# A change to a kernel

A Trainium2 kernel in raw Bass. Each change is traced through the code before it is run; then its result is given, and at the end why.

## The inputs

From the reference program:

~~~python
D_MODEL = 2048
BATCH = 1
SEQ = 256
DEPTH = 1
MIX_WIDTH = D_MODEL
DIFF_WIDTH = MIX_WIDTH // 2
MLA_WIDTH = MIX_WIDTH - DIFF_WIDTH
DH_DIFF = 64
DV_DIFF = 2 * DH_DIFF
H_DIFF = DIFF_WIDTH // DV_DIFF
QK_NOPE = 128
QK_ROPE = 64
QK_HEAD = QK_NOPE + QK_ROPE
V_MLA = 128
H_MLA = MLA_WIDTH // V_MLA
Q_LORA = 512
KV_LORA = 256
ROPE_THETA = 10000.0
D_FF = ((8 * D_MODEL + 3 * 256 - 1) // (3 * 256)) * 256
REL_BUCKETS = 32
REL_MAX_DIST = 128
Q_BLOCK = 128
EPS = 1e-6
Q_DIFF_COLS = H_DIFF * 2 * DH_DIFF
K_DIFF_COLS = H_DIFF * 2 * DH_DIFF
V_DIFF_COLS = H_DIFF * DV_DIFF
IN_COLS = Q_DIFF_COLS + K_DIFF_COLS + V_DIFF_COLS + Q_LORA + KV_LORA + QK_ROPE
N_MEM = 256
BRANCH_W = 1024
N_BRANCH = 3
CHUNK = 128
SG_GROUPS = 8
SG_GROUP_W = BRANCH_W // SG_GROUPS
SSM_GROUP_W = 16
SSM_GROUPS = BRANCH_W // SSM_GROUP_W
SSM_STATE = 64
XA_HEADS = 4
XA_HEAD_DIM = BRANCH_W // XA_HEADS
N_IN = 7 * BRANCH_W + N_BRANCH * D_MODEL
DT_MIN = 1e-3
DT_MAX = 1e-1
EIG_CLIP = 1e-4
def setup_inputs(seed=0):
    out = dict(first_inputs(seed))
    for name, value in second_inputs(seed + 1).items():
        if name != "x":
            out[name + "_2"] = value
    return out
def setup_inputs(seed=0):
    import zlib
    import numpy as np
    out = dict(_drawn_inputs(seed))
    spreads = {}
    factors = {'g_norm1': 8.0,
     'g_q_diff': 8.0,
     'g_k_diff': 8.0,
     'lambda_vecs': 8.0,
     'g_subln': 23.774,
     'g_q_a': 8.0,
     'g_kv_a': 8.0,
     'g_q_mla': 8.0,
     'g_k_mla': 8.0,
     'g_norm2': 7.068,
     'mem_norm_g_2': 41.711,
     'sg_ln_g_2': 42.456,
     'sg_ln_b_2': 64.0,
     'ssm_a_re_2': 64.0,
     'ssm_a_im_2': 26.352,
     'ssm_log_dt_2': 27.616,
     'ssm_b_re_2': 35.032,
     'ssm_b_im_2': 37.008,
     'ssm_c_re_2': 36.416,
     'ssm_c_im_2': 37.72,
     'glu_w_2': 27.0,
     'glu_b_2': 64.0,
     'pre_norm_g_2': 4.963,
     'post_norm_g_2': 8.0,
     'sg_w_2': 2.723,
     'sg_b_2': 8.0,
     'ssm_d_2': 8.0}
    for name, (base, spread) in spreads.items():
        noise = np.random.default_rng([zlib.crc32(name.encode()), seed]).standard_normal(out[name].shape)
        drawn = base * np.exp(spread * noise) if base else spread * noise
        out[name] = __import__('jax').numpy.asarray(drawn.astype(out[name].dtype))
    for name, factor in factors.items():
        out[name] = (out[name] * factor).astype(out[name].dtype)
    return out
~~~

## The kernel

This version passes the check below. Parts that the changes do not touch are left out, as marked.

~~~python
from contextlib import ExitStack, contextmanager
import numpy as np
import concourse.bass as bass
from concourse import mybir
F32 = mybir.dt.float32
F32R = mybir.dt.float32r
ALU = mybir.AluOpType
ACT = mybir.ActivationFunctionType
AXX = mybir.AxisListType.X
P = 128
SEQ = 256
TT = SEQ // P
D = 2048
KD = D // P
W = 512
# ... lines 16 to 19 left out
BW = 1024
IN2 = 7 * BW + 3 * D
SLOTS = 4
# ... lines 23 to 30 left out
ROWS = {}
# ... lines 32 to 38 left out
WIDE_ROWS = {"c": "c", "g_norm1": "g_norm1", "g_norm2": "g_norm2", "mem_g": "mem_norm_g_2", "pre_g": "pre_norm_g_2"}
ROW_DMAS = len(ROWS) - len(WIDE_ROWS) + 2
SMALL_DMAS = 8
S0 = "gggg"
S1 = "gagagaga"
A8 = "aaaaaaaa"
G8 = "gggggggg"
# ... lines 46 to 51 left out
PARTS6 = ["gb"] * 6 + ["g"] * 2
QUARTERS = 4
TAU = 64
# ... lines 55 to 60 stand in the diff
          "a0", "a1", "a2", "a3", "read2", "x0", "x1", "x2", "x3", "read3", "y00", "y01", "y10", "y11", "b0", "b1", "b2", "b3",
          "m0", "m1", "m2", "m3", "m4", "m5", "m6", "m7"])
TILE = {name: k for k, name in enumerate(TILES)}
LINKS = {('act', 'diff'): 2, ('dve', 'diff'): 8, ('dve', 'mla'): 4, ('pool', 'diff'): 2}
class Place:
    SERIES = ("raw", "ring", "fold", "unit", "block", "chunk", "ada", "head", "norm", "tanh", "high", "link")
    def __init__(self, engine, name, link):
        self.engine, self.name, self.sem = engine, name, link
# ... lines 69 to 75 left out
    def slot(self, series, slots):
        assert self.i is None or self.per.get(series, 0) % slots == 0
        return self.n[series] % slots
    def behind(self, start, u):
        return start + u - self.n["unit"]
    def landed(self):
        v = 16 * (self.n["raw"] // SLOTS + 1)
        return v if self.i is None else self.i * (16 * self.per["raw"] // SLOTS) + v
# ... lines 84 to 88 left out
    def loop(self, key, count, **per):
        if self.sem is not None:
            per["link"] = LINKS.get((self.name, key), 0)
        before = dict(self.n)
# ... lines 93 to 96 left out
        for s in self.SERIES:
            if s == "link" and self.n[s] - before[s] != per.get(s, 0):
                raise AssertionError(("LINK", self.name, key, self.n[s] - before[s]))
            assert self.n[s] - before[s] == per.get(s, 0), (self.name, key, s, self.n[s] - before[s])
            self.n[s] = before[s] + count * per.get(s, 0)
def build(nc, t, out):
    ctx = ExitStack()
    with ctx:
        def sb(name, shape, dt=F32, stack=ctx):
            return stack.enter_context(nc.sbuf_tensor(name, shape, dt))
        def sem(name):
            return ctx.enter_context(nc.semaphore(name))
        raw = sb("raw", [P, SLOTS, 2, W])
        w_hi = sb("w_hi", [P, SLOTS, 2, W], F32R)
        w_lo = sb("w_lo", [P, SLOTS, 2, W], F32R)
# ... lines 112 to 139 left out
        part_sums = sb("part_sums", [P, TT, 4])
# ... lines 141 to 146 left out
        with ExitStack() as ph:
            x_tok = sb("x_tok", [P, TT, D], stack=ph)
            m_tok = sb("m_tok", [P, TT, D], stack=ph)
            ring = sb("ring", [P, RING, AW], stack=ph)
            k_tok = sb("k_tok", [P, TT, BW], stack=ph)
# ... lines 152 to 176 left out
            lg = sb("lg", [P, 2, 2, W], stack=ph)
            bias_t = sb("bias_t", [P, HD, TT, SEQ], stack=ph)
        scaled_mla = lg[:, :, 1, 0:2 * P].rearrange("p s (a n) -> p s a n", a=TT)
# ... lines 180 to 188 stand in the diff
            y_x = y_ax[:, 2048:4096].rearrange("p (a n) -> p a n", a=TT)
            x1_back = y_ax[:, :].rearrange("p (a n) -> p a n", a=TT)
            uT = sb("uT", [P, 8, SEQ], stack=ph)
# ... lines 192 to 200 left out
            with ExitStack() as q:
                prep = sb("prep", [P, 8 * BW], stack=q)
# ... lines 203 to 213 left out
            with ExitStack() as q:
                m_hi = sb("m_hi", [P, KD, SEQ], F32R, stack=q)
            st = sb("st", [P, 2 * D], stack=ph)
# ... lines 217 to 227 stand in the diff
        psum = ctx.enter_context(nc.psum_tensor("psum", [P, 8, W], F32))
        line_dram = nc.dram_tensor("rel_line", (HD, P, W), F32, kind="Internal").ap()
        x1_dram = nc.dram_tensor("x1_kept", (P, TT * D), F32, kind="Internal").ap()
        landed = [sem(f"landed{i}") for i in range(SLOTS)]
        ring_landed = [sem(f"ring_landed{i}") for i in range(RING)]
        ring_used = sem("ring_used")
        raw_used, hi_ready, units_multiplied = sem("raw_used"), sem("hi_ready"), sem("units_multiplied")
# ... lines 235 to 243 left out
        rows_in, mem_in, x_in, small_in, gate_b_in = (sem(n) for n in ("rows_in", "mem_in", "x_in", "small_in", "gate_b_in"))
        consts_set, c_tanh = sem("consts_set"), sem("c_tanh")
        mem_scaled, x_scaled, comb_set = sem("mem_scaled"), sem("x_scaled"), sem("comb_set")
        line_summed, line_set, line_out, bias_in = (sem(n) for n in ("line_summed", "line_set", "line_out", "bias_in"))
# ... lines 248 to 252 left out
        head_out, head_scaled, head_oT, head_high, head_done = (sem("head_" + n) for n in ("out", "scaled", "oT", "high", "done"))
        latent_copied, latent_squared, pe_ready = sem("latent_copied"), sem("latent_squared"), sem("pe_ready")
        x1_in, x1_set, xn_set, x1_out, x1_block, x1_squared = (sem(n) for n in ("x1_in", "x1_set", "xn_set", "x1_out", "x1_block", "x1_squared"))
        hidden_set = sem("hidden_set")
        ssm_in, sgw_in, sgw_masked, parts_set, ln_in, side_in, pe_in = (
            sem(n) for n in ("ssm_in", "sgw_in", "sgw_masked", "parts_set", "ln_in", "side_in", "pe_in"))
# ... lines 259 to 265 left out
        merged_set, post_in, x1_back_in, out_squared, out_set, stored = (
            sem(n) for n in ("merged_set", "post_in", "x1_back_in", "out_squared", "out_set", "stored"))
# ... lines 268 to 275 left out
        def _(sp):
# ... lines 277 to 280 left out
            def load(seg, src=None):
                for kind in seg:
# ... lines 283 to 290 left out
                    s = pl.slot("raw", SLOTS)
# ... lines 292 to 304 left out
            load(G8, ["xa_wv", 0, W, W])
# ... lines 306 to 308 left out
            for b in range(3):
                load("gaga" if b < 2 else "gg", ["w_q_b", 0, b * W, W])
# ... lines 311 to 335 left out
            for part in (3, 1, 0, 2, 5, 4, 6):
                for b in range(2):
                    load(S0 + S0, ["w_in_2", 0, part * BW + b * W, W])
            for b in range(4):
                load(S0 + S0, ["w_in_2", 0, 7 * BW + b * W, W])
                load(S0, ["w_branch", 0, b * W, W])
            with pl.loop("branch2", 4, raw=12) as i:
                load(S0 + S0, ["w_in_2", 0, i * W + (7 * BW + 2 * D), W])
# ... lines 344 to 346 left out
            with pl.loop("branch1", 4, raw=12) as i:
                load(S0 + S0, ["w_in_2", 0, i * W + (7 * BW + D), W])
# ... lines 349 to 352 left out
            for a in range(TT):
                for h in range(2):
                    sp.wait_ge(out_set, 2 * a + h + 1)
                    sp.dma_start(tok_view(out)[:, a, h * BW:(h + 1) * BW], out_t[:, a, h * BW:(h + 1) * BW]).then_inc(stored, 16)
            sp.wait_ge(stored, 16 * 2 * TT)
        @block.tensor
        def _(pe):
            pl = Place(pe, "pe", None)
            pe.sem_inc(units_multiplied, SLOTS)
            pe.sem_inc(raw_used, SLOTS)
# ... lines 363 to 369 left out
            def turn(srcs, rows=P):
                bank = 4 + pl.slot("chunk", 2)
                pe.wait_ge(chunks_taken, pl.at("chunk", 1))
                for j, src in enumerate(srcs):
# ... lines 374 to 380 left out
            def operand_ready():
                pe.wait_ge(chunks_taken, pl.at("chunk", 2))
            def banks_free():
                operand_ready()
# ... lines 385 to 387 left out
            def begin(hi, lo, tile, units, width=W):
                state.update(hi=hi, lo=lo, tile=tile, u=0, units=units, width=width)
            def multiply(seg):
                for kind in seg:
                    if kind != "g":
                        pl.step("fold")
                        pl.step("ring" if kind == "b" else "raw")
                        continue
                    pl.step("raw")
                    b, u, units, width = pl.slot("block", 2), state["u"], state["units"], state["width"]
                    if u == 0:
                        pe.wait_ge(pair_taken[b], pl.at("block", 0) // 2 + 1 if pl.i is None else taken_value(b))
                    pe.wait_ge(raw_used, pl.at("raw", SLOTS))
                    s = pl.slot("unit", SLOTS)
                    for a in range(TT):
                        for kk in range(2):
                            k = state["tile"] + 2 * u + kk
                            cut = slice(a * P, (a + 1) * P)
                            for n, (x, w) in enumerate(((state["hi"], w_hi), (state["lo"], w_hi), (state["hi"], w_lo))):
                                last = pe.matmul(pair(b)[:, a, 0:width], x[:, k, cut], w[:, s, kk, 0:width],
                                                 start=(u == 0 and kk == 0 and n == 0),
                                                 stop=(u == units - 1 and kk == 1 and n == 2))
                    last.then_inc(units_multiplied, 1)
                    pl.step("unit")
                    state["u"] += 1
                    if state["u"] == units:
                        pl.step("block")
            def taken_value(b):
                return pl.i * (pl.per["block"] // 2) + (pl.n["block"] // 2 + 1)
            def sum_ada():
# ... lines 418 to 422 left out
                else:
                    pe.wait_ge(raw_used, pl.at("raw", SLOTS))
# ... lines 425 to 434 left out
            def turn_and_multiply(x, kinds, ready=None):
# ... lines 436 to 452 left out
                for u in range(8):
                    pe.wait_ge(chunks_taken, 2 + before + u + 1)
                    multiply(kinds[u] if isinstance(kinds, list) else kinds)
# ... lines 456 to 460 left out
            pe.wait_ge(rows_in, 16 * ROW_DMAS)
# ... lines 462 to 465 left out
            multiply("b" * KD)
# ... lines 467 to 469 left out
            operand_ready()
            for m in range(3):
                begin(x_hi, x_lo, 0, 8)
                multiply(B2)
                sum_ada()
                if m == 1:
# ... lines 476 to 478 left out
                    for j, k in enumerate((18, 8, 13, 20, 21)):
# ... lines 480 to 482 left out
            begin(x_hi, x_lo, 0, 8)
            multiply(G8)
# ... lines 485 to 488 left out
            for b in range(1, 8):
                begin(x_hi, x_lo, 0, 8, W if b < 7 else IN1 - 7 * W)
                multiply(B6)
# ... lines 492 to 496 left out
            def turn_weights(s, wgt, done, h):
                pe.wait_ge(done, h)
# ... lines 499 to 542 left out
            multiply(A8)
# ... lines 544 to 548 left out
            for b in range(3):
                begin(c_hi, c_lo, 0, 2)
                multiply("gaga" if b < 2 else "gg")
            for b in range(4):
                begin(c_hi, c_lo, 4, 1)
                multiply("ga")
            sum_ada()
            banks_free()
            def begin_mla(ahead):
# ... lines 558 to 565 left out
                for s in range(2):
# ... lines 567 to 569 left out
                    for a in range(TT):
                        to = psum[:, 4 * s + 2, a * SEQ:(a + 1) * SEQ]
                        pe.matmul(to, stT[:, s, 0, a * P:(a + 1) * P], stT[:, s, 0, SEQ:2 * SEQ], start=True, stop=False)
                        last = pe.matmul(to, stT[0:64, s, 1, a * P:(a + 1) * P], stT[0:64, s, 1, SEQ:2 * SEQ],
# ... lines 574 to 589 left out
            for b in range(4):
                begin(x_hi, x_lo, 0, 8)
                multiply(D_LATE if b in (0, 2) else D_EVEN)
                if b % 2:
                    sum_ada()
            def turn_hidden(n):
                pe.wait_ge(hidden_set, n)
                turn_all(hid, 4)
            def ffn_body(seg, n=None, last=False):
                begin(x_hi, x_lo, 0, 8)
                multiply(seg)
                multiply(seg)
                if n is not None:
                    turn_hidden(n)
                if last:
                    sum_ada()
                begin(x_hi, x_lo, 0, 8)
                multiply(S0 + S0)
            turn_and_multiply(xn, "ga", lambda u: pe.wait_ge(xn_set, 2 if u < 2 else 4))
            begin(x_hi, x_lo, 0, 8)
            multiply(S0 + S0)
            for b in range(1, 4):
# ... lines 612 to 627 stand in the diff
                if n >= 2:
                    pe.wait_ge(tile_free[n % 2], n // 2)
                return psum[:, 4 + n % 2, :]
            def turned_tile(name, srcs):
                to = tile(name)
                for j, src in enumerate(srcs):
                    last = pe.transpose(to[:, j * P:(j + 1) * P], src, ident[:, :])
# ... lines 635 to 637 left out
            def up_to(u):
                while pl.n["unit"] - first < u:
                    at = pl.n["unit"] - first
                    if at < 0:
                        if (at + DOWN2) % 10 == 0:
                            begin(f_hi, f_lo, 0, 10)
                    elif at >= F_END:
                        if (at - F_END) % 8 == 0:
                            begin(m_hi, m_lo, 0, 8)
                    elif at < XG_END:
                        if at % 8 == 0:
                            begin(x_hi, x_lo, 0, 8)
                    elif BR2_END <= at < GLU_END:
                        if at % 4 == 0:
                            begin(yb_hi, yb_lo, 0, 4)
                    else:
                        c = (at - (XG_END if at < BR2_END else GLU_END)) % 12
                        if c == 0:
                            begin(x_hi, x_lo, 0, 8)
                        elif c == 8:
                            begin(yo_hi, yo_lo, 0, 4)
                    multiply("g")
# ... lines 660 to 670 left out
            def read(k):
                pe.wait_ge(states_set, k + 1)
                to = tile(f"read{k}")
                for f in range(2):
                    for ri in range(2):
                        for q in range(4):
                            rows = slice(32 * q, 32 * q + 32)
                            last = pe.matmul(to[rows, f * SEQ:(f + 1) * SEQ], cT[:, ri, 2 * k + f, rows],
                                             states[:, :, ri, 4 * f + q, :], start=(ri == 0), stop=(ri == 1), skip_group_check=True)
                last.then_inc(tile_full, 1)
            def gate_z(k):
                to = tile(f"z{k}")
                for g in (2 * k, 2 * k + 1):
                    last = pe.matmul(to[:, g % 2 * 256:g % 2 * 256 + 256], sgT[:, g, :], y_x[:, :, g * P:(g + 1) * P],
# ... lines 685 to 689 left out
            def score(h):
                pe.wait_ge(q_turned, h + 1)
                to = tile(f"s{h}")
                for a in range(TT):
                    for j in range(2):
                        last = pe.matmul(to[:, a * SEQ:(a + 1) * SEQ], q_T[:, h % 2, j * SEQ + a * P:j * SEQ + (a + 1) * P],
# ... lines 696 to 700 left out
            def weigh_x(h):
                pe.wait_ge(x_wT_set, h + 1)
                to = tile(f"o{h}")
                for i in range(TT):
                    for kt in range(2):
                        last = pe.matmul(to[:, i * 256:(i + 1) * 256], x_wT[:, h % 2, kt * SEQ + i * P:kt * SEQ + (i + 1) * P],
                                         mem_v[:, kt, h * 256:(h + 1) * 256], start=(kt == 0), stop=(kt == 1))
                last.then_inc(tile_full, 1)
# ... lines 709 to 714 stand in the diff
                    turn_x(2 * b - 2 + j)
            up_to(4)
            turn_x(6)
# ... lines 718 to 722 left out
            operand_ready()
# ... lines 724 to 729 left out
            for at, name, wide in ((20, "B", wide_b), (24, "C", wide_c)):
# ... lines 731 to 735 left out
            for k in range(2):
                turned_tile(f"G{k}", [sgw[:, 4 * k + j, :] for j in range(4)])
# ... lines 738 to 814 left out
            pe.wait_ge(tile_free[0], TILE["x1"] // 2 + 1)
# ... lines 816 to 852 left out
        def _(act):
# ... lines 854 to 861 left out
            def split(seg, width=W):
                for kind in seg:
                    if kind == "g":
                        s, r = pl.slot("unit", SLOTS), pl.slot("raw", SLOTS)
                        act.wait_ge(landed[r], pl.landed())
                        act.wait_ge(units_multiplied, pl.at("unit", 1))
                        act.activation(w_hi[:, s, :, 0:width], raw[:, r, :, 0:width], ACT.Copy).then_inc(hi_ready, 1)
                        pl.step("unit")
                    pl.step("raw")
# ... lines 871 to 896 left out
            def all_multiplied():
                act.wait_ge(units_multiplied, pl.at("unit", SLOTS))
            def copy_out(dst, beyond, width=W):
                p = pl.slot("block", 2)
                act.wait_ge(units_multiplied, pl.at("unit", SLOTS - beyond))
# ... lines 902 to 906 left out
            def tanh_out(dst, beyond):
                p = pl.slot("block", 2)
                act.wait_ge(units_multiplied, pl.at("unit", SLOTS - beyond))
# ... lines 910 to 912 left out
            def mean_square(x, junk, slot):
                for a in range(TT):
                    last = act.activation(junk[a], x[:, a, :], ACT.Square, accum_out=stats[:, slot, a:a + 1])
# ... lines 916 to 934 left out
            split(G8)
# ... lines 936 to 939 left out
            split(S0)
            copy_out(k_tok[:, :, 0:W], 4)
            split(S0 + S0)
            copy_out(mem_v[:, :, 0:W], 4)
            split(S0 + S0)
            copy_out(k_tok[:, :, W:2 * W], 4)
            split(S0)
# ... lines 947 to 952 left out
            for b in range(1, 8):
                width = W if b < 7 else IN1 - 7 * W
                split(S0, width)
                copy_out(proj[:, :, (b - 1) * W:b * W], 4)
                split(S0, width)
# ... lines 958 to 960 left out
            act.wait_ge(line_out, 16)
            for slot, lo, hi in ((3, 3072, 3584), (4, 3584, 3840)):
                for a in range(TT):
                    last = act.activation(squares[:, a, 0:hi - lo], proj[:, a, lo:hi], ACT.Square, accum_out=stats[:, slot, a:a + 1])
# ... lines 965 to 968 left out
            for a in range(TT):
                act.activation(squares[:, a, :], proj[:, a, 0:D], ACT.Square).then_inc(qk_squared, 1)
# ... lines 971 to 982 left out
            def weights_diff(ahead):
                for s in range(2):
                    act.wait_ge(head_max, pl.at("head", ahead + s + 1))
                    for c in range(2):
                        for a in range(TT):
                            e = lg[:, s, c, a * SEQ:(a + 1) * SEQ]
                            k = 2 * c + a
                            last = act.activation(e, e, ACT.Exp, bias=small[:, s, k:k + 1], accum_out=small[:, s, 4 + k:5 + k])
                    last.then_inc(head_exp, 1)
            def end_diff(i, then):
                for s in range(2):
                    take_weights(s, stT[:, s, 1, :], pl.at("head", s + 1))
                for s in range(2):
                    act.wait_ge(head_out, pl.at("head", s + 1))
                    for a in range(TT):
                        last = act.activation(staged[:, s, 4 + a, :], psum[:, 4 * s + 3, a * P:(a + 1) * P], ACT.Square,
                                              scale=P ** -0.5, accum_out=stats[:, 5 + s, a:a + 1])
# ... lines 1000 to 1005 left out
            split(A8)
# ... lines 1007 to 1017 left out
            split("gaga")
            for b in range(1, 3):
                split("gaga" if b < 2 else "gg")
                copy_out(proj[:, :, (b - 1) * W:b * W], 2)
            split("ga")
            copy_out(proj[:, :, 2 * W:3 * W], 1)
            for b in range(1, 4):
                split("ga")
# ... lines 1026 to 1029 left out
            for a in range(TT):
                act.activation(squares[:, a, 0:1536], qm[:, a, :], ACT.Square).then_inc(latent_squared, 1)
            for a in range(TT):
                act.activation(lg[:, a, :, :].rearrange("p c (h n) -> p (c h) n", n=P),
                               kvm[:, a, :].rearrange("p (h n) -> p h n", n=256)[:, :, 0:P], ACT.Square).then_inc(latent_squared, 1)
# ... lines 1035 to 1041 left out
            def weights_mla(ahead):
                for s in range(2):
                    act.wait_ge(head_max, pl.at("head", ahead + s + 1))
                    for a in range(TT):
                        last = act.activation(lg[:, s, 0, a * SEQ:(a + 1) * SEQ], psum[:, 4 * s + 2, a * SEQ:(a + 1) * SEQ], ACT.Exp,
                                              bias=small[:, s, a:a + 1], scale=SC_MLA, accum_out=small[:, s, 4 + a:5 + a])
# ... lines 1048 to 1060 left out
            with pl.loop("mla", HD // 2 - 1, head=2) as i:
                end_mla(i, lambda: begin_mla(2))
                weights_mla(2)
# ... lines 1064 to 1083 stand in the diff
            def high_hidden(at):
                for k in range(2):
                    high(f_hi[:, bass.ds(at + 2 * k, 2), :])
            def ffn_body(seg, at=None):
                split(seg + seg + S0)
                if at is not None:
                    high_hidden(at)
                    act.wait_ge(chunks_turned, pl.at("chunk", 0))
                tanh_out(hid[:, :, :], 4)
                split(S0)
            split(S0)
            tanh_out(hid[:, :, :], 4)
            split(S0)
            pl.step("block", 2)
            for b in range(3):
                ffn_body(S1, b * 4)
                pl.step("block", 2)
# ... lines 1101 to 1116 stand in the diff
                split("g" * (first + u + LEAD - pl.n["unit"]))
            def take(name, dst):
                n = TILE[name]
# ... lines 1120 to 1128 left out
            def copy_to(dst, ready, b):
                p = pl.slot("block", 2)
                act.wait_ge(units_multiplied, pl.at("unit", SLOTS - LEAD))
# ... lines 1132 to 1137 left out
            def tanh_gate():
                p = pl.slot("block", 2)
                act.wait_ge(units_multiplied, pl.at("unit", SLOTS - LEAD))
# ... lines 1141 to 1160 left out
            def exp_x(h):
                n, s = TILE[f"s{h}"], h % 2
                act.wait_ge(x_max, h + 1)
                for a in range(TT):
                    last = act.activation(x_w[:, s, a * SEQ:(a + 1) * SEQ], psum[:, 4 + n % 2, a * SEQ:(a + 1) * SEQ], ACT.Exp,
                                          bias=small[:, s, a:a + 1], scale=SC_X, accum_out=small[:, s, 4 + a:5 + a])
# ... lines 1167 to 1175 left out
            def gelu_square(k):
                act.wait_ge(y_summed, k + 1)
                act.activation(gel[:, :, :], uT[:, 2 * k:2 * k + 2, :], ACT.Square, scale=0.044715 ** 0.5).then_inc(y_squared, 1)
            def gelu_tanh(k):
                act.wait_ge(y_poly, k + 1)
# ... lines 1181 to 1200 stand in the diff
            up_to(16)
            copy_to(y_a, bx_copied, 1)
            up_to(18)
# ... lines 1204 to 1280 left out
            act.wait_ge(units_multiplied, first + BR0_END + SLOTS)
# ... lines 1282 to 1304 left out
            act.wait_ge(units_multiplied, first + BR2_END + SLOTS)
# ... lines 1306 to 1308 left out
            act.wait_ge(units_multiplied, first + GLU_END + SLOTS)
# ... lines 1310 to 1319 left out
            for b in range(4):
                split("g" * max(0, first + min(F_END + 8 * b + 8 + LEAD, OUT_END) - pl.n["unit"]))
                p = pl.slot("block", 2)
                act.wait_ge(units_multiplied, first + F_END + 8 * b + 8 + SLOTS)
                for a in range(TT):
                    last = act.activation(gel[:, :, :], pair(p)[:, a, :].rearrange("p (k t) -> p k t", k=2), ACT.Square,
                                          accum_out=part_sums[:, a, b:b + 1])
# ... lines 1327 to 1330 left out
        def _(dve):
            pl = Place(dve, "dve", dve_link)
            link = pl.link
            def work(seg, width=W):
                for kind in seg:
                    r = pl.slot("raw", SLOTS)
                    if kind == "g":
                        s = pl.slot("unit", SLOTS)
                        dve.wait_ge(hi_ready, pl.at("unit", 1))
                        dve.tensor_tensor(w_lo[:, s, :, 0:width], raw[:, r, :, 0:width], w_hi[:, s, :, 0:width].bitcast(F32),
                                          ALU.subtract).then_inc(raw_used, 1)
                        pl.step("unit")
                    else:
                        g, k = pl.n["fold"] // KD, pl.n["fold"] % KD
                        to, c = sums_of(g), c_act[:, 2, k:k + 1]
                        if kind == "b":
                            s = pl.slot("ring", RING)
                            src = ring[:, s, :]
                            dve.wait_ge(ring_landed[s], 16 * (pl.n["ring"] // RING + 1))
                            dve.wait_ge(ring_used, pl.at("ring", RING))
                            before = g - 1 if g < BY_RING else g
                        else:
                            src = raw[:, r, :, :].rearrange("p a n -> p (a n)")
                            dve.wait_ge(landed[r], pl.landed())
                            dve.wait_ge(raw_used, pl.at("raw", SLOTS))
                            before = g
                        if k:
                            last = dve.scalar_tensor_tensor(to, src, c, to, ALU.mult, ALU.add)
                        else:
                            if before > 0:
                                dve.wait_ge(ada_summed, before)
                            last = dve.tensor_scalar(to, src, c, None, ALU.mult)
                        pl.step("fold")
                        if kind == "b":
                            last.then_inc(ring_used, 1)
                            pl.step("ring")
                            continue
                        last.then_inc(raw_used, 1)
                    pl.step("raw")
# ... lines 1370 to 1399 left out
            def scale_tokens(dst, src, slot, done):
                dve.wait_ge(norm_given, pl.at("norm", 1))
                pl.step("norm")
                for a in range(TT):
                    dve.tensor_scalar(dst[:, a, :], src[:, a, :], stats[:, slot, a:a + 1], None, ALU.mult).then_inc(done, 1)
# ... lines 1405 to 1597 left out
            def rotate(dst, x, tmp, cos, sin):
                lo, hi = (slice(0, 32),), (slice(32, 64),)
                at = (slice(None),) * (len(x.shape) - 1)
                x1, x2, d1, d2 = x[at + lo], x[at + hi], dst[at + lo], dst[at + hi]
                dve.tensor_tensor(d1, x1, cos, ALU.mult)
# ... lines 1603 to 1605 left out
                link(dve.tensor_tensor(tmp, x1, sin, ALU.mult))
# ... lines 1607 to 1663 left out
            def add_gated(b, beyond, signal=True):
                p = pl.slot("block", 2)
                cut = slice(b * W, (b + 1) * W)
                dve.wait_ge(units_multiplied, pl.at("unit", SLOTS - beyond))
# ... lines 1668 to 1671 left out
                link(dve.tensor_tensor(x1[:, :, cut], x1[:, :, cut], xn[:, :, cut], ALU.add))
                if signal:
                    dve.sem_inc(x1_block, 1)
            dve.wait_ge(x1_in, 16)
            for b in range(4):
                seg = D_LATE if b in (0, 2) else D_EVEN
                work(seg[:8])
                if b > 0:
                    add_gated(b - 1, seg[:8].count("g"))
                work(seg[8:])
# ... lines 1682 to 1687 left out
            dve.sem_inc(x1_set, 1)
            def sum_parts(slot, sem, count):
                dve.wait_ge(sem, count)
                dve.tensor_reduce(stats[:, slot, 0:TT], part_sums[:, :, :], AXX, ALU.add).then_inc(norm_asked, 1)
# ... lines 1692 to 1694 left out
            for cut in (slice(0, W), slice(W, D)):
                for a in range(TT):
                    dve.tensor_scalar(xn[:, a, cut], x1[:, a, cut], stats[:, 8, a:a + 1], None, ALU.mult).then_inc(xn_set, 1)
# ... lines 1698 to 1702 left out
            def gate_hidden():
                p = pl.slot("block", 2)
                dve.wait_ge(tanh_ready, pl.at("tanh", 1))
                dve.scalar_tensor_tensor(hid[:, :, :], hid[:, :, :], 1.0, pair(p), ALU.add, ALU.mult).then_inc(pair_taken[p], 1)
                pl.step("block")
            def up_hidden(beyond):
                p = pl.slot("block", 2)
                dve.wait_ge(units_multiplied, pl.at("unit", SLOTS - beyond))
                dve.wait_ge(pair_taken[1 - p], taken_now(1 - p))
                dve.scalar_tensor_tensor(hid[:, :, :], hid[:, :, :], 0.5, pair(p), ALU.mult, ALU.mult).then_inc(pair_taken[p], 1)
                pl.step("block")
                pl.step("tanh")
                dve.wait_ge(pair_taken[p], taken_now(p))
                dve.sem_inc(hidden_set, 1)
                dve.sem_inc(tanh_used, 1)
            def low_hidden(at):
                for k in range(2):
                    cut = bass.ds(at + 2 * k, 2)
                    low(f_hi[:, cut, :], f_lo[:, cut, :])
            def ffn_body(seg, at=None, g=None):
                work(seg)
                if at is not None:
                    up_hidden(4)
                work(seg + S0)
                if at is not None:
                    low_hidden(at)
# ... lines 1729 to 1731 left out
                work(S0)
            work(S0)
            gate_hidden()
            work(S0)
            for b in range(1, 4):
# ... lines 1737 to 1745 stand in the diff
                work(S0 + S0)
            work(S0)
            add_gated(3, 4, False)
            work(S0 + S0)
            gate_hidden()
# ... lines 1751 to 1758 stand in the diff
            th = acc[:, :, :]
            def gate_into(dst, b, by=0.5):
                p = pl.slot("block", 2)
# ... lines 1762 to 1869 left out
            def merge(c, first_branch=False):
                g = pl.slot("block", 2)
                dve.wait_ge(tanh_ready, pl.at("tanh", 1))
                dve.wait_ge(units_multiplied, pl.at("unit", SLOTS - LEAD))
# ... lines 1874 to 1880 left out
                dve.sem_inc(tanh_used, 1)
                dve.sem_inc(merged_set, 1)
                pl.step("block", 2)
# ... lines 1884 to 1889 stand in the diff
                for j in range(2):
                    up_to(10 * b + 4 + 2 * j - DOWN2)
                    low_x(2 * b - 2 + j)
            up_to(0)
            add_gated(3, LEAD)
            dve.sem_inc(x1_set, 1)
# ... lines 1896 to 1901 left out
            dve.wait_ge(norm_given, pl.at("norm", 1))
            pl.step("norm")
            dve.tensor_scalar(gate_rs[:, :], stats[:, 9, 0:TT], 0.125, None, ALU.mult)
# ... lines 1905 to 1912 stand in the diff
            up_to(36)
            dve.wait_ge(v_copied, 2)
            for a in range(TT):
# ... lines 1916 to 1929 left out
            dve.wait_ge(ln_in, 32)
# ... lines 1931 to 1936 left out
            link(dve.tensor_tensor(y_x, y_x, ln_rows[:, 0:1, :].to_broadcast([P, TT, BW]), ALU.mult))
            up_to(46)
            link(dve.tensor_tensor(y_x, y_x, ln_rows[:, 1:2, :].to_broadcast([P, TT, BW]), ALU.add))
# ... lines 1940 to 2115 left out
            for b in range(2):
# ... lines 2117 to 2119 left out
                dve.wait_ge(units_multiplied, pl.at("unit", SLOTS - LEAD))
# ... lines 2121 to 2151 left out
            dve.wait_ge(post_in, 16)
            for b in range(4):
                work("g" * max(0, first + min(F_END + 8 * b + 8 + LEAD, OUT_END) - pl.n["unit"]))
# ... lines 2155 to 2165 left out
            dve.wait_ge(x1_back_in, 16)
            for a in range(TT):
                for h in range(2):
                    half = slice(h * BW, (h + 1) * BW)
# ... lines 2170 to 2172 left out
        def _(pool):
# ... lines 2174 to 2178 left out
            for name, (at, n) in ROWS.items():
# ... lines 2180 to 2182 left out
                if name in ("g_q_diff", "g_k_diff"):
                    for j in range(2):
                        pool.dma_start(v_rows[at:at + 1, j * 64:j * 64 + 64], src.unsqueeze(0)).then_inc(rows_in, 16)
                else:
                    pool.dma_start(v_rows[at:at + n, :], src[0:n * P].rearrange("(k n) -> k n", n=P)).then_inc(rows_in, 16)
            pool.dma_start(rb_rows[:, :], t["rel_bias"]).then_inc(small_in, 16)
            pool.dma_start(onehot[:, :], t["onehot"]).then_inc(small_in, 16)
            pool.dma_start(lv_rows[:, :, :].rearrange("p a n -> p (a n)"), t["lambda_vecs"].partition_broadcast(P)).then_inc(small_in, 16)
            for k, name in enumerate(("ssm_a_re_2", "ssm_a_im_2")):
                pool.dma_start(sm[:, k, :], t[name].rearrange("(j g) n -> j (g n)", g=2)).then_inc(small_in, 16)
            pool.dma_start(ldt[:, :], t["ssm_log_dt_2"].rearrange("(j g) -> j g", g=2)).then_inc(small_in, 16)
            for k, name in enumerate(("cos", "sin")):
# ... lines 2195 to 2205 left out
            pool.dma_start(gate_row[:, :], t["b_ada"][2 * D:3 * D].partition_broadcast(P)).then_inc(gate_b_in, 16)
            pool.wait_ge(line_set, 1)
            pool.dma_start(line_dram, rb_line[:, :].unsqueeze(1).to_broadcast([HD, P, W])).then_inc(line_out, 16)
            pool.wait_ge(line_out, 16)
# ... lines 2210 to 2213 left out
            for k, name in enumerate(("g_q_mla", "g_k_mla")):
                pool.dma_start(pe_gain[:, k, :], t[name][P:P + 64].partition_broadcast(P)).then_inc(pe_in, 16)
# ... lines 2216 to 2225 left out
            inverse_root(None, 32, 192)
            pool.wait_ge(head_done, 2 + 16)
            pool.dma_start(x1[:, :, :], tok_view(t["x"])).then_inc(x1_in, 16)
# ... lines 2229 to 2244 stand in the diff
            f3 = [ssm_cols[:, 3 + k, :].unsqueeze(2).to_broadcast([P, 32, 16]) for k in range(2)]
            for k, sign in ((0, ALU.subtract), (1, ALU.add)):
                pool.tensor_tensor(prep_t[0], prep_b[0], f3[k], ALU.mult)
                pl.link(pool.tensor_tensor(prep_t[1], prep_b[1], f3[1 - k], ALU.mult))
                pl.link(pool.tensor_tensor(prep_t[0], prep_t[0], prep_t[1], sign))
                b_to = wide_b[k].rearrange("p (j g h) -> p j g h", g=2, h=16)
                c_to = wide_c[k].rearrange("p (f g n) -> p f g n", g=2, n=64)
                for g in range(2):
                    pool.tensor_scalar(b_to[:, :, g, :], prep_t[0], side[:, g:g + 1], None, ALU.mult)
                for g in range(2):
                    last = pool.tensor_scalar(c_to[:, :, g, :], prep_c[k], side[:, 2 + g:3 + g], 1.0 if k == 0 else -1.0, ALU.mult, ALU.mult)
                pl.link(last)
            pool.sem_inc(parts_set, 1)
            pool.wait_ge(sgw_in, 16)
            pool.affine_select(out=sgw, in_=sgw, compare_op=ALU.is_ge, fill=0.0, base=0, pattern=[[0, 8], [-1, P]],
                               channel_multiplier=1).then_inc(sgw_masked, 1)
            def phases(k):
                b, cut = k % 2, slice(8 * k, 8 * k + 8)
                if k >= 2:
                    pool.wait_ge(phases_used, k - 1)
                    spare = bT[:, :, 0:2, :].rearrange("p r f n -> p r (f n)")
                else:
                    spare = prep[:, 0:512].rearrange("p (r n) -> p r n", r=2)
# ... lines 2268 to 2272 left out
                while n < TAU:
                    old, new = e[:, :, :, 0:n], e[:, :, :, n:2 * n]
                    cos, sin = (e[:, i:i + 1, :, n - 1:n].to_broadcast([P, 2, 8, n]) for i in range(2))
                    tmp = spare[:, :, 0:8 * n].rearrange("p r (j t) -> p r j t", t=n)
                    pool.tensor_tensor(new, old, cos, ALU.mult)
                    pl.link(pool.tensor_tensor(tmp, old, sin, ALU.mult))
                    pool.tensor_tensor(new[:, 0], new[:, 0], tmp[:, 1], ALU.subtract)
                    pl.link(pool.tensor_tensor(new[:, 1], new[:, 1], tmp[:, 0], ALU.add))
                    n *= 2
# ... lines 2282 to 2287 stand in the diff
            pool.dma_start(glu_row, t["glu_b_2"].partition_broadcast(P)).then_inc(glu_row_in, 16)
            phases(2)
            phases(3)
            pool.wait_ge(yb_set, 2)
            pool.dma_start(gate_row[:, :], t["post_norm_g_2"].partition_broadcast(P)).then_inc(post_in, 16)
# ... lines 2293 to 2299 stand in the diff
    rel = np.arange(-(SEQ - 1), SEQ)
    n = np.abs(rel)
    large = 8 + (np.log(np.maximum(n, 1).astype(np.float32) / np.float32(8)) / np.float32(np.log(16.0)) * np.float32(8)).astype(np.int32)
# ... lines 2303 to 2310 left out
_FLAT = ("c", "b_ada", "g_norm1", "g_q_diff", "g_k_diff", "lambda_vecs", "g_subln", "g_q_a", "g_kv_a", "g_q_mla", "g_k_mla",
         "g_norm2", "pre_norm_g_2", "post_norm_g_2", "mem_norm_g_2", "sg_ln_g_2", "sg_ln_b_2", "sg_b_2", "ssm_log_dt_2",
# ... lines 2313 to 2338 left out
~~~

## The check

Each version is built for the chip and then run in the instruction-level simulator with its race detector on. The run must end, and the outputs must be finite and agree with the reference within bounds. A version can fail by a data race, a semaphore race, a deadlock, NaN or inf, wrong values, a read of memory that it has not written, or a refusal by the build. The simulator fills memory that was never written with NaN and refuses most reads of bytes that still belong to an earlier tile. The race detector takes semaphore waits and drains, with what follows from them, as order. Queue order serves between TensorE's matmuls and transposes, except in the row-tile case below; on another engine it does not order a compute instruction's write after an earlier compute instruction's read, whatever the distance. It also counts as data races, when nothing orders them, two engines on one PSUM bank and 32-partition quadrant, reads included; two matmuls from different row tiles of one tiling mode into one bank and quadrant; and two Pool instructions in which different Q7 cores both read or both write the same 16 partitions, the cores being counted from each operand's start partition. A wait on an engine's compute instruction covers its earlier compute instructions. Most reads of SBUF or PSUM bytes last written under another tensor's name are refused, padding included.

## Change 1, to the kernel above

~~~diff
--- before.py
+++ after.py
@@ -55,6 +55,7 @@
 PHASE_BLOCKS = SEQ // TAU
 LEAD = 4
 DOWN2 = 40
+DOWN1_END = 32 + 64 + 10 + 32 + 6 * 16 + 4 * 12
 XG_END, BR0_END, BR2_END, GLU_END, F_END, OUT_END = 112, 160, 208, 216, 264, 296
 TILES = (["bx0", "bx1", "bx2", "bx3", "B0", "B1", "B2", "B3", "C0", "C1", "C2", "C3", "G0", "G1", "z0", "z1", "z2", "z3",
           "read0", "q0", "q1", "s0", "w0", "s1", "q2", "o0", "w1", "s2", "q3", "o1", "w2", "s3", "o2", "w3", "o3", "read1",
@@ -180,9 +181,10 @@
         with ExitStack() as ph:
             x1 = sb("x1", [P, TT, D], stack=ph)
             xn = sb("xn", [P, TT, D], stack=ph)
+            hid = sb("hid", [P, TT, W], stack=ph)
             f_hi = sb("f_hi", [P, 24, SEQ], F32R, stack=ph)
             f_lo = sb("f_lo", [P, 24, SEQ], F32R, stack=ph)
-            hid = sb("hid", [P, TT, W], stack=ph)
+            x1_spare = sb("x1_spare", [P, TT, W], stack=ph)
         with ExitStack() as ph:
             y_ax = sb("y_ax", [P, 4096], stack=ph)
             y_a = y_ax[:, 0:2048].rearrange("p (a n) -> p a n", a=TT)
@@ -217,11 +219,11 @@
             states = st[:, :].rearrange("p (b r j t) -> p b r j t", b=PHASE_BLOCKS, r=2, t=TAU)
         ln_rows = gate_row[:, :].rearrange("p (k n) -> p k n", k=2)
         prep_t = [prep[:, k * 512:(k + 1) * 512].rearrange("p (j h) -> p j h", h=16) for k in range(2)]
-        prep_b = [prep[:, BW + k * 512:BW + (k + 1) * 512].rearrange("p (j h) -> p j h", h=16) for k in range(2)]
-        prep_c = [prep[:, 2 * BW + k * 512:2 * BW + (k + 1) * 512].rearrange("p (f n) -> p f n", n=64) for k in range(2)]
-        wide_b = [prep[:, (3 + k) * BW:(4 + k) * BW] for k in range(2)]
-        wide_c = [prep[:, (5 + k) * BW:(6 + k) * BW] for k in range(2)]
-        sgw = prep[:, 7 * BW:8 * BW].rearrange("p (g n) -> p g n", n=P)
+        prep_b = [prep[:, 6 * BW + k * 512:6 * BW + (k + 1) * 512].rearrange("p (j h) -> p j h", h=16) for k in range(2)]
+        prep_c = [prep[:, 7 * BW + k * 512:7 * BW + (k + 1) * 512].rearrange("p (f n) -> p f n", n=64) for k in range(2)]
+        wide_b = [prep[:, (2 + k) * BW:(3 + k) * BW] for k in range(2)]
+        wide_c = [prep[:, (4 + k) * BW:(5 + k) * BW] for k in range(2)]
+        sgw = prep[:, BW:2 * BW].rearrange("p (g n) -> p g n", n=P)
         acc_a = acc[:, :, :].rearrange("p a n -> p (a n)")
         def sums_of(g):
             return acc_b[:, :] if g < BY_RING and g % 2 == 0 else acc_a
@@ -612,16 +614,19 @@
                 ffn_body(S1, b, b % 2 == 1)
             with pl.loop("ffn", 2, raw=16, unit=16, block=2, chunk=2) as i:
                 ffn_body(S0, i + 4)
+            begin(f_hi, f_lo, 0, 12)
+            multiply("gg")
             turn_hidden(6)
+            multiply(G8)
             operand_ready()
-            for b in range(4):
+            multiply("gg")
+            for b in range(1, 4):
                 begin(f_hi, f_lo, 0, 12)
                 multiply("g" * 12)
+            assert pl.n["unit"] == DOWN1_END
             ffn_body(S0)
             with pl.loop("ffn2", 4, raw=16, unit=16, block=2, chunk=2) as i:
                 ffn_body(S0, i + 7)
-            turn_hidden(11)
-            operand_ready()
             first = pl.n["unit"] + DOWN2
             def tile(name):
                 n = TILE[name]
@@ -709,6 +714,10 @@
             def turn_x(k):
                 pe.wait_ge(x1_block, 4 + k // 2 + 1)
                 turn([x1[:, a, (2 * k + j) * P:(2 * k + j + 1) * P] for j in range(2) for a in range(TT)])
+            up_to(2 - DOWN2)
+            turn_hidden(11)
+            up_to(8 - DOWN2)
+            operand_ready()
             for b in range(1, 4):
                 for j in range(2):
                     up_to(10 * b + 4 + 2 * j - DOWN2)
@@ -1064,20 +1073,21 @@
                 pl.step("head", 2)
             end_mla(HD // 2 - 1, lambda: None)
             pl.step("head", 2)
-            def square_block(b, done):
+            def square_block(b, done, to):
                 act.wait_ge(x1_block, done)
                 for a in range(TT):
-                    last = act.activation(hid[:, a, :], x1[:, a, b * W:(b + 1) * W], ACT.Square, accum_out=part_sums[:, a, b:b + 1])
+                    last = act.activation(to[a], x1[:, a, b * W:(b + 1) * W], ACT.Square, accum_out=part_sums[:, a, b:b + 1])
                 pl.link(last)
                 act.sem_inc(x1_squared, 1)
+            spare = [x1_spare[:, a, :] for a in range(TT)]
             for b in range(4):
                 seg = D_LATE if b in (0, 2) else D_EVEN
                 split("g" * seg[:8].count("g"))
                 if b:
-                    square_block(b - 1, b)
+                    square_block(b - 1, b, spare)
                 split("g" * seg[8:].count("g"))
             pl.step("block", 4)
-            square_block(3, 4)
+            square_block(3, 4, spare)
             pl.step("norm")
             all_multiplied()
             high_and_split(x_hi, "ga", lambda k: comb[:, 1, k:k + 1], lambda k: mod_cols[:, 2, k:k + 1])
@@ -1101,16 +1111,15 @@
             with pl.loop("ffn", 2, raw=16, unit=16, block=2, chunk=2, tanh=1) as i:
                 ffn_body(S0, i * 4 + 12)
                 pl.step("block", 2)
+            split(S0 + "gg")
             high_hidden(20)
-            for b in range(4):
-                split("g" * 12)
+            split("g" * 42)
             pl.step("block", 4)
             ffn_body(S0)
             pl.step("block", 2)
             with pl.loop("ffn2", 4, raw=16, unit=16, block=2, chunk=2, tanh=1) as i:
                 ffn_body(S0, i * 4)
                 pl.step("block", 2)
-            high_hidden(16)
             pl.step("block", 4)
             first = pl.n["unit"] + DOWN2
             def up_to(u):
@@ -1181,20 +1190,23 @@
                 act.activation(gel[:, :, :], gel[:, :, :], ACT.Tanh, scale=0.7978845608028654).then_inc(y_tanh, 1)
             def high_x(k):
                 high(x_hi[:, 2 * k:2 * k + 2, :], [col("pre_g", 2 * k), col("pre_g", 2 * k + 1)])
+            hidden = [hid[:, a, :] for a in range(TT)]
+            up_to(2 - DOWN2)
+            high_hidden(16)
             for b in range(1, 4):
                 up_to(10 * b - DOWN2)
-                square_block(b - 1, 4 + b)
+                square_block(b - 1, 4 + b, hidden)
                 for j in range(2):
                     up_to(10 * b + 4 + 2 * j - DOWN2)
                     high_x(2 * b - 2 + j)
             up_to(0)
-            square_block(3, 8)
+            square_block(3, 8, hidden)
             up_to(4)
             high_x(6)
             up_to(5)
             high_x(7)
             up_to(8)
-            act.wait_ge(x1_out, 16)
+            act.wait_ge(x1_out, 16 * 4)
             act.wait_ge(rs_set, 1)
             pl.step("norm")
             copy_to(y_a, bx_copied, 0)
@@ -1737,9 +1749,11 @@
                 ffn_body(S1, b * 4 - 4, {1: 10, 3: 11}.get(b))
             with pl.loop("ffn", 2, raw=16, unit=16, block=2, chunk=2, high=2, tanh=1) as i:
                 ffn_body(S0, i * 4 + 12)
-            up_hidden(0)
+            work(S0)
+            up_hidden(4)
+            work("gg")
             low_hidden(20)
-            work(S0 + S0 + S0)
+            work("gg" + S0)
             for b in range(1, 4):
                 work(S0)
                 add_gated(b - 1, 4, False)
@@ -1751,8 +1765,6 @@
             work(S0)
             with pl.loop("ffn2", 4, raw=16, unit=16, block=2, chunk=2, high=2, tanh=1) as i:
                 ffn_body(S0, i * 4)
-            up_hidden(0)
-            low_hidden(16)
             first = pl.n["unit"] + DOWN2
             def up_to(u):
                 work("g" * (first + u + LEAD - pl.n["unit"]))
@@ -1884,6 +1896,10 @@
                 pl.step("tanh")
             def low_x(k):
                 low(x_hi[:, 2 * k:2 * k + 2, :], x_lo[:, 2 * k:2 * k + 2, :], True)
+            up_to(-DOWN2)
+            up_hidden(LEAD)
+            up_to(2 - DOWN2)
+            low_hidden(16)
             for b in range(1, 4):
                 up_to(10 * b - DOWN2)
                 add_gated(b - 1, LEAD)
@@ -1905,8 +1921,8 @@
             link(dve.tensor_scalar(half_rs[:, :], stats[:, 9, 0:TT], 0.5, None, ALU.mult))
             dve.sem_inc(rs_set, 1)
             pl.step("block", 6)
+            up_to(30)
             dve.wait_ge(phases_set, 1)
-            up_to(30)
             rotate_drive(0)
             up_to(34)
             rotate_drive(1)
@@ -2229,16 +2245,18 @@
             inverse_root(8, TT, D)
             pool.wait_ge(x1_set, 1)
             pool.dma_start(gate_row[:, :], t["b_ada"][5 * D:6 * D].partition_broadcast(P)).then_inc(gate_b_in, 16)
-            pool.wait_ge(x1_set, 2)
+            pool.wait_ge(units_multiplied, DOWN1_END + SLOTS)
             for k, name in enumerate(("ssm_b_re_2", "ssm_b_im_2")):
                 pool.dma_start(prep_b[k], t[name].rearrange("(j g) p h -> (g p) j h", g=2)).then_inc(ssm_in, 16)
             for k, name in enumerate(("ssm_c_re_2", "ssm_c_im_2")):
                 pool.dma_start(prep_c[k], t[name].rearrange("(f g) h n -> (g h) f n", g=8)).then_inc(ssm_in, 16)
+            kept = x1_dram.rearrange("p (a n) -> p a n", a=TT)
+            for b in range(4):
+                pool.wait_ge(x1_block, 4 + b + 1)
+                pool.dma_start(kept[:, :, b * W:(b + 1) * W], x1[:, :, b * W:(b + 1) * W]).then_inc(x1_out, 16)
+            pool.wait_ge(x1_set, 2)
+            pool.dma_start(sgw, t["sg_w_2"].rearrange("g q k -> q g k")).then_inc(sgw_in, 16)
             inverse_root(9, TT, D)
-            pool.dma_start(x1_dram, x1[:, :, :].rearrange("p a n -> p (a n)")).then_inc(x1_out, 16)
-            pool.dma_start(sgw, t["sg_w_2"].rearrange("g q k -> q g k")).then_inc(sgw_in, 16)
-            for k, name in enumerate(("sg_ln_g_2", "sg_ln_b_2")):
-                pool.dma_start(ln_rows[:, k, :], t[name].partition_broadcast(P)).then_inc(ln_in, 16)
             pool.wait_ge(ssm_in, 16 * 4)
             pool.wait_ge(side_in, 16)
             pool.wait_ge(ssm_cols_set, 1)
@@ -2282,6 +2300,8 @@
                 pl.link(pool.tensor_tensor(turn_64[:, b], e[:, :, :, TAU - 1], ssm_cols[:, 2:3, cut].to_broadcast([P, 2, 8]), ALU.mult))
                 pool.sem_inc(phases_set, 1)
             phases(0)
+            for k, name in enumerate(("sg_ln_g_2", "sg_ln_b_2")):
+                pool.dma_start(ln_rows[:, k, :], t[name].partition_broadcast(P)).then_inc(ln_in, 16)
             inverse_root(10, TT, 1)
             phases(1)
             pool.wait_ge(z_taken, 1)
@@ -2293,7 +2313,7 @@
             pool.wait_ge(merged_set, 9)
             pool.dma_start(y_ax[:, :], x1_dram).then_inc(x1_back_in, 16)
             inverse_root(11, TT, D)
-            for s_, n_ in ((rows_in, 16 * ROW_DMAS), (x1_back_in, 16), (line_out, 16), (x1_out, 16), (post_in, 16)):
+            for s_, n_ in ((rows_in, 16 * ROW_DMAS), (x1_back_in, 16), (line_out, 16), (x1_out, 16 * 4), (post_in, 16)):
                 pool.wait_ge(s_, n_)
 _OUT = (1, SEQ, D)
 def constants():
~~~

### Trace

1. Hunks in order.
- `DOWN1_END` is a new constant: 32+64+10+32+96+48 = 282.
- `ph` stack of `x1`: `hid` moves ahead of `f_hi`, and `x1_spare` is added at the end.
- `prep`: new places for `prep_b`, `prep_c`, `wide_b`, `wide_c` and `sgw`.
- PE: `turn_hidden(6)` now falls inside down1 block 0, with an assert after it. `turn_hidden(11)` now falls inside down2 block 0.
- ACT: `square_block` takes a target, and `high_hidden(20)` and `high_hidden(16)` move. The `x1_out` wait becomes 64.
- DVE: `up_hidden` and `low_hidden` move for both down phases. `up_to(30)` goes before the `phases_set` wait.
- Pool: ssm loads wait on `units_multiplied`, x1 is stored in four DMAs, and the `sgw` and `ln` loads move. The final wait is 64.

2. Is the asserted constant right? The key/value blocks are 4 of 8 units (32). The input blocks are 8 of 8 (64). `w_q_b` gives 3 blocks of 2 and then `w_kv_b` 4 of 1 (10). The D blocks are 4x8 (32). FFN bodies: the opening one, three in `range(1, 4)`, two in the loop, so 6x16 = 96. Down1 is 2+8+2+36 = 48. The total of 282 agrees. `pe.sem_inc(units_multiplied, SLOTS)` offsets the semaphore by 4, so Pool's wait for 286 means every down1 unit is done.

3. Bytes per partition in the `x1` stack: x1 0-16K, xn 16-32K, hid 32-36K, f_hi 36-60K, f_lo 60-84K, x1_spare 84-88K. In the next stack y_ax is 0-16K and uT 16-24K. Lines 192 to 200 are left out, so the base of `prep` is not printed. If it is 56K, `prep_b` at 24K into it covers 80-84K, which is f_lo chunks 20 to 23, and `prep_c` covers 84-88K, which is x1_spare. That fits an early load exactly, because down2 uses chunks 0 to 19 only (10 units of two). It also makes `prep` end at 88K, so x1_spare would add no peak space. The fit supports the placement without proving it.

4. Is the early ssm load ordered after the old users of 80-88K? f_lo[20:24] is written by DVE `low_hidden(20)` and read by PE in down1; 286 covers both, through `operand_ready`. x1_spare is written by ACT squares, whose `pl.link(last)` precedes `x1_squared`. DVE sums these before xn exists, and PE's FFN reads depend on xn. Both are ordered.

5. Within `prep`: prep_t 0..1, sgw 1..2, wide_b 2..4, wide_c 4..6, prep_b 6..7, prep_c 7..8, in units of BW. Nothing overlaps. The first 2 KiB serve as `spare` for phases 0 and 1, after prep_t, as before. `sgw` and the wide parts lie over f_lo chunks live in down2, but `sgw` is loaded after `x1_set` 2, which follows `add_gated(3, LEAD)`, and that waits for all down2 units. Later tensors from lines 203 to 213, and `m_hi` and `st`, share some of these bytes. Their bases are left out, and whether any is written before PE's G transposes cannot be read here.

6. Down1 by hand, with u relative. DVE does `work(S0)` for units 0-3. ACT can split those, since unit 3 needs only unit -1 multiplied. `up_hidden(4)` waits at n+0, the end of the previous body, with no down1 dependence, and sets `hidden_set` 6. PE does units 0,1 on pair 1, whose last reader `gate_hidden` is past, then turns. ACT has split six units; unit 5 needs unit 1 multiplied, which PE does before the turn. Then come `high_hidden(20)`, DVE units 4,5, and `low_hidden(20)`. PE's G8 is units 2-9: 2-5 are available at once, 6-9 after low. No cycle. Counts: ACT 4+2+42 = 48; DVE 4+2+2+4 = 12 in block 0.

7. Do units 8 and 9 read chunks 16-19 before they are taken? PE's `operand_ready()` now comes only after unit 9. `turn` waits `chunks_taken` at n+1, while `operand_ready` waits n+2. Each `turn_hidden` takes two turns, and the second waits until the chunk just before the pair was taken. So after `turn_hidden(6)`, everything from turn 5 is taken. Units 10, 11 read chunks 20-23 after `operand_ready`. The question closes.

8. Down2: `first` is computed before any unit. DVE `up_to(-DOWN2)` works 4 units, then `up_hidden(LEAD)`, two more, `low_hidden(16)`. ACT splits 6, then high. PE does 2, turns, goes on to 8, then `operand_ready`; units 8, 9 read chunks 16-19. Units 2-7 read 4-15, turned by 8, 9 and 10, and taken by the same argument. At 10-40, DVE has 14 units worked and waits for 10 multiplied. This fits.

9. Is `hid` overwritten too early? ACT writes it as junk from `square_block(0, 5, hidden)`, after `high_hidden(16)` waited for both turned chunks, so PE's reads are done. `ffn_body(S0)` after down1 writes hid after `high_hidden(20)`, likewise. The last junk write, `square_block(3, 8, hidden)`, may end after `x1_set` 2. Pool's compute that could reuse 32-36K comes after `inverse_root(9)`, which needs the sum over `x1_squared`. The sgw DMA, issued before it, lies at 60-64K on the inferred layout.

10. x1 stores: `x1_block` gets 4 increments in the attention phase, none in down1 (`False`), and 5..8 in down2, all from DVE after `link(...)`. Each DMA takes exactly cut b, [128, 2, 512] on both sides, and no later write of that cut is printed before the wait. The DMAs share `x1_out`. The Trainium skill's DMA page warns that partial counts of a shared semaphore are ambiguous, yet ACT and Pool wait only for the full 64. The read back to `y_ax` waits `merged_set` 9, which lies downstream of ACT's `x1_out` wait.

11. Pool order and hangs: `b_ada` for down1's gate is issued before the 286 wait. Stores wait 5..8, DVE reaches 8 without Pool, and `inverse_root(9)` comes after. ACT at `up_to(8)` needs 64, available by then. The `ln` rows load after phases(0), and DVE's `phases_set` wait comes before its `ln_in` wait; the printed part of phases(0) has no wait for k=0. gate_row's old reader, `add_gated`, is past by `x1_set` 2.

12. Weighing: no printed line gives a fault. The riskiest new access is the early load into `prep_b` and `prep_c` while down2 still runs. It is closed by `pool.wait_ge(units_multiplied, DOWN1_END + SLOTS)`, given the layout that fits. What remains is a data race under the moved `sgw` or wide parts, if a tensor in the left-out lines is written there early. The forecast is a pass.

Verdict before the run: it passes the check (chance of passing: 75 in 100).

### Result

The version passed the check. It also gave the right result on a Trainium2 chip.

## Why change 1 passed

A near version failed with a data race:

~~~text
RaceCondition: Single-core race (core 0)
WRITE(hid) without proper synchronization with prior op WRITE(ring) that updates ring_landed0 to 512, but this WRITE only waited on ring_landed0 >= 496. The prior op is SDMA packets on HWDGE queue of SP (qSPDynamicHW) engines 0,1,2,3,4,5,6,7,8,9,10,11,12,13,14,15 (#259 on engine 0).
Prior Instruction I-572 :  SP DMACopy wait:S[ring_used]>=125 out=[dt.float32@ring_set:[[4096, 128], [1, 1024]]] in=[dt.float32@in_w_ada_set+18882560:[[12288, 128], [1, 1024]]] queue=qSPDynamicHW mode=Copy oob_is_err=True cce_op=AluOpType.bypass single_packet=False ant_dge_precooked=True  update:S[ring_landed0]+=16
[cut]
~~~

From that version to this one:

~~~diff
--- before.py
+++ after.py
@@ -185,4 +185,5 @@
             f_hi = sb("f_hi", [P, 24, SEQ], F32R, stack=ph)
             f_lo = sb("f_lo", [P, 24, SEQ], F32R, stack=ph)
+            x1_spare = sb("x1_spare", [P, TT, W], stack=ph)
         with ExitStack() as ph:
             y_ax = sb("y_ax", [P, 4096], stack=ph)
@@ -1073,18 +1074,19 @@
             end_mla(HD // 2 - 1, lambda: None)
             pl.step("head", 2)
-            def square_block(b, done):
+            def square_block(b, done, to):
                 act.wait_ge(x1_block, done)
                 for a in range(TT):
-                    last = act.activation(hid[:, a, :], x1[:, a, b * W:(b + 1) * W], ACT.Square, accum_out=part_sums[:, a, b:b + 1])
+                    last = act.activation(to[a], x1[:, a, b * W:(b + 1) * W], ACT.Square, accum_out=part_sums[:, a, b:b + 1])
                 pl.link(last)
                 act.sem_inc(x1_squared, 1)
+            spare = [x1_spare[:, a, :] for a in range(TT)]
             for b in range(4):
                 seg = D_LATE if b in (0, 2) else D_EVEN
                 split("g" * seg[:8].count("g"))
                 if b:
-                    square_block(b - 1, b)
+                    square_block(b - 1, b, spare)
                 split("g" * seg[8:].count("g"))
             pl.step("block", 4)
-            square_block(3, 4)
+            square_block(3, 4, spare)
             pl.step("norm")
             all_multiplied()
@@ -1189,14 +1191,15 @@
             def high_x(k):
                 high(x_hi[:, 2 * k:2 * k + 2, :], [col("pre_g", 2 * k), col("pre_g", 2 * k + 1)])
+            hidden = [hid[:, a, :] for a in range(TT)]
             up_to(2 - DOWN2)
             high_hidden(16)
             for b in range(1, 4):
                 up_to(10 * b - DOWN2)
-                square_block(b - 1, 4 + b)
+                square_block(b - 1, 4 + b, hidden)
                 for j in range(2):
                     up_to(10 * b + 4 + 2 * j - DOWN2)
                     high_x(2 * b - 2 + j)
             up_to(0)
-            square_block(3, 8)
+            square_block(3, 8, hidden)
             up_to(4)
             high_x(6)
~~~

The weak point is moving `hid` ahead of `f_hi`. Each stack names `ph` and, by the printed order, starts at the same base. `x_tok` and `m_tok` take 32 KiB per partition, so `ring` starts at 32 KiB. `x1` and `xn` also take 32 KiB, so `hid` now starts there, on the ring's first 4096-byte slot. During the D blocks SP still fills the ring with `w_ada`, while ACT's `square_block` writes junk squares.

In the near version that junk went to `hid`. The message names it: `WRITE(hid)` had followed only `ring_landed0 >= 496`, 31 loads of slot 0, while I-572 raises it to 512, the 32nd. ACT's `x1_block` wait carries only the ring waits DVE has made by then.

Here those squares go to `x1_spare`, at 84 to 88 KiB. `hid` is first written in the FFN. By then DVE has waited for and folded its ring loads, and `xn_set`, PE's turns and ACT's wait on them carry that order. The `hidden` target is used only in down2, later still. In the kernel before the change `hid` lay at 80 to 84 KiB, and that address protected it.

The rule, that a compute write over a DMA's bytes must be ordered after the DMA's completion, comes from the message and the DMA page.

The trace in hindsight. The forecast rested on closing order and hang risks (6 to 11), and those recount: 282 units, the wait for 286, chunks 16 to 19 read by units 8 and 9, `x1_out` at 64. The decisive risk was missed: step 3 put `hid` at "32-36K" but never set it beside `ring`, and steps 4 and 9 asked about `x1_spare` and `hid` only against their own users and later ones. Step 12 therefore named another access as the riskiest. Steps 3, 5 and 9 rested on an inferred base for `prep`, and step 11 partly on unseen lines of `phases`. The pass settles that the moved `sgw`, `prep_b` and `prep_c` loads and Pool's writes of the moved wide parts raise no reported race; it does not print the layout.

To carry over. When a buffer moves within a stack that shares addresses with an earlier one, add up both layouts and check every writer of the moved buffer, scratch outputs included, against DMAs still filling the old tensor there.
